# A change to a kernel

A Trainium2 kernel in Tile. Each change is traced through the code before it is run; then its result is given, and at the end why.

## The inputs

From the reference program:

~~~python
D_MODEL = 1024
BATCH = 1
SEQ = 256
DEPTH = 2
DEC_BATCH = 1
DEC_SEQ = 1024
PAST_LEN = 256
GRID_W = 64
EPS = 1e-6
QBLOCK = 128
ROPE_BASE = 10000.0
H_A = 8
NOPE_DIM = 64
ROPE_DIM = 32
V_DIM = 64
QK_DIM = NOPE_DIM + ROPE_DIM
Q_RANK = 256
KV_RANK = 128
W_A = H_A * V_DIM
H_B = 4
DH_B = 128
W_B = H_B * DH_B
CHUNK = 64
W_C = 512
CONV_W = 3
H_D = 8
DH_D = 64
W_D = H_D * DH_D
WIN_R = 8
WIN_C = 16
EVEN_SPLITS = (Q_RANK, KV_RANK, ROPE_DIM, W_A, W_B, W_B, W_B, 2 * H_B, 2 * H_B, W_B, W_B)
EVEN_IN = Q_RANK + KV_RANK + ROPE_DIM + W_A + 5 * W_B + 4 * H_B
ODD_SPLITS = (W_C, W_C, W_C, W_C, W_D, W_D, W_D, W_D)
ODD_IN = 4 * W_C + 4 * W_D
kernel_name = 'hybrid_mla_mlstm_conv_natten_diffusion_step'
~~~

The reference program's inputs, by name, type and shape:

~~~text
x_prompt: float32 [1, 256, 1024]
x_sample: float32 [1, 1024, 1024]
c: float32 [1, 1024]
cache_mla_ckv: float32 [1, 1, 256, 128]
cache_mla_kpe: float32 [1, 1, 256, 32]
state_mlstm_C: float32 [1, 1, 2, 4, 128, 128]
state_mlstm_n: float32 [1, 1, 2, 4, 128]
state_mlstm_m: float32 [1, 1, 2, 4]
cache_na_k: float32 [1, 1, 256, 8, 64]
cache_na_v: float32 [1, 1, 256, 8, 64]
c_ctx: float32 [1024]
norm_w: float32 [2, 1024]
ada_w: float32 [2, 1024, 3072]
ada_b: float32 [2, 3072]
ev_w_in: float32 [1, 1024, 3504]
ev_q_a_norm: float32 [1, 256]
ev_kv_a_norm: float32 [1, 128]
ev_w_q_b: float32 [1, 256, 768]
ev_w_kv_b: float32 [1, 128, 1024]
ev_q_norm: float32 [1, 96]
ev_k_norm: float32 [1, 96]
ev_b_i: float32 [1, 2, 4]
ev_b_f: float32 [1, 2, 4]
ev_h_norm: float32 [1, 512]
ev_w_out: float32 [1, 1024, 1024]
od_w_in: float32 [1, 1024, 4096]
od_conv_w: float32 [1, 3, 512]
od_conv_b: float32 [1, 512]
od_q_norm: float32 [1, 64]
od_k_norm: float32 [1, 64]
od_rpb: float32 [1, 8, 15, 31]
od_w_out: float32 [1, 1024, 1024]
~~~

## The kernel

This version passes the check below. Parts that the changes do not touch are left out, as marked.

~~~python
from contextlib import ExitStack, contextmanager
import numpy as np
import concourse.bass as bass
import concourse.tile as tile
from concourse import mybir
from concourse.masks import make_identity
F32 = mybir.dt.float32
F32R = mybir.dt.float32r
I32 = mybir.dt.int32
AF = mybir.ActivationFunctionType
ALU = mybir.AluOpType
AX = mybir.AxisListType
PSUM = bass.MemoryType.PSUM
DRAM = bass.MemoryType.DRAM
P = 128
D = 1024
KB = 8
TS, TP = 1024, 256
NT = TS + TP
NTILE = NT // P
GROUPS = [(0, 512), (512, 512), (1024, 256)]
EPS = 1e-6
NEG = -1.0e30
SMALL = 432
NQ = 80
FP = 7
# ... lines 27 to 37 stand in the diff
SMG = 4100
PRM = (2650, 3000)
PRL = (18650, 2700)
PRS = 4600
# ... lines 42 to 51 stand in the diff
DEV = 10800
STS = 800
AMS, EXS, SIDE0, MXS = (4300, 1950, 15500, (11850, 3100))
MODS = ((1, 3), (2, 2), (4, 2), (5, 3), (6, 3), (7, 1), (8, 1), (9, 2), (10, 4), (12, 1), (13, 2))
def f(ap):
    return ap.bitcast(F32)
class Rows:
    def __init__(self, tiles):
        self.tiles = tiles
    def __getitem__(self, at):
        p, k, c = at
# ... lines 63 to 66 left out
    def pair(pool, name, groups=3):
# ... lines 68 to 70 left out
class Kern:
# ... lines 72 to 80 left out
    def last(self, engine):
        return next(i for i in reversed(self.nc.cur_bb.bb.instructions) if i.engine == engine)
    @contextmanager
    def chained(self, *engines):
        cur = self.nc.cur_bb
        traced, last = cur.bb.instructions, {}
# ... lines 87 to 91 left out
        for i in traced[start:]:
            if i.engine in engines:
                if i.engine in last:
                    self.tc.add_manual_dep(i, last[i.engine], info, reason="chained")
                last[i.engine] = i.name
# ... lines 97 to 115 left out
    def split_w(self, src, n, short=False, tag="w"):
        nc, wp = self.nc, self.wp
        st = wp.tile([P, n], F32, name=tag + "s", tag=tag + "s")
        nc.sync.dma_start(st, src)
        hi = wp.tile([P, n], F32R, name=tag + "h", tag=tag + "h")
        lo = wp.tile([P, n], F32R, name=tag + "l", tag=tag + "l")
        nc.scalar.activation(hi, st, AF.Copy)
# ... lines 123 to 141 left out
    def consts(self, cp):
        nc, I = self.nc, self.I
        self.ident = cp.tile([P, P], F32, name="ident")
        make_identity(nc, self.ident)
# ... lines 146 to 166 left out
    def main(self, ctx):
        tc, nc, I, O = self.tc, self.nc, self.I, self.O
        cp = ctx.enter_context(self.pool(name="const", bufs=1))
        dp = ctx.enter_context(self.pool(name="dram", bufs=1, space=DRAM))
        self.cp, self.dp = cp, dp
        self.consts(cp)
        self.d_q = dp.tile([8, 2, 96, NT], F32, name="d_q")
        self.d_k = dp.tile([8, 2, 96, 1536], F32, name="d_k")
        self.d_V = dp.tile([8, P, 12, P], F32, name="d_V")
# ... lines 176 to 181 stand in the diff
        self.d_mix1 = dp.tile([8, P, NT], F32, name="d_mix1")
        am = [cp.tile([P, KB, 2], F32, name=f"am{l}") for l in range(2)]
        bm = [cp.tile([P, KB, 2], F32, name=f"bm{l}") for l in range(2)]
        gm = [cp.tile([P, KB, 2], F32, name=f"gm{l}") for l in range(2)]
        self.am, self.bm, self.gm = am, bm, gm
        self.layer0()
        if self.upto >= 4:
            self.layer1()
    def layer0(self):
        nc, I = self.nc, self.I
        with ExitStack() as ps, ExitStack() as hs:
            hp = hs.enter_context(self.pool(name="h0", bufs=1, side="left"))
            hh, hl = Rows.pair(hp, "h", 2)
            with ExitStack() as ls:
                with self.pool(name="small", bufs=1, side="right") as sp:
                    with self.pool(name="smallw", bufs=1, side="right") as swp, \
                            self.pool(name="start", bufs=1, side="right") as xp:
                        with self.pool(name="mod", bufs=1, side="left") as mp, \
                                self.pool(name="psI", bufs=1, space=PSUM) as self.ps_i:
                            self.start(sp, swp, xp, mp, hp, hh, hl)
                        for x, t in zip("hl", (hh, hl)):
                            t.tiles.append(hp.tile([P, KB, TP], F32R, name=f"h{x}2", tag=f"h{x}2"))
                        self.ps_s = ps.enter_context(self.pool(name="ps0s", bufs=3, space=PSUM))
# ... lines 205 to 209 left out
                        self.at = 0
# ... lines 211 to 237 left out
    def mod_rows(self, ps, rows, tag, bufs=None):
        nc = self.nc
        for o in (0, 512):
            for c in range(2):
                pt = ps.tile([P, 512], F32, name=tag, tag=tag, bufs=bufs)
                for i in range(4):
                    nc.tensor.transpose(pt[:, i * P:(i + 1) * P], self.sil2[:, o // P + i, c:c + 1].to_broadcast([P, P]), self.ident)
                yield nc.scalar.activation, rows[c][:, o:o + 512], pt, AF.Copy
    def start(self, sp, wp, xp, mp, hp, hh, hl):
# ... lines 247 to 255 left out
        scr = hp.tile([P, 2, 1024], F32, name="sqs", tag="hh2")
        rows = hp.tile([P, 2, 1024], F32, name="silrow", tag="hl2")
        self.rrow = rrow = mp.tile([P, 1024], F32, name="rrow")
        acc = lambda: self.ps_i.tile([P, 512], F32, name="acc", tag="acc", bufs=6)
# ... lines 260 to 274 left out
        def rstd(os, sums, rps):
            nt = 2 * len(os)
            rs = xp.tile([P, 6], F32, name="rs_o", tag="rs_o")[:, :nt]
            yield from self.start_rstd(xp, rs, sums, nt)
            for i in range(0, nt, 4):
                rp, m = rps(), min(4, nt - i)
                for y in range(m):
                    nc.tensor.transpose(rp[:, y * P:(y + 1) * P], rs[:, i + y:i + y + 1].to_broadcast([P, P]), self.ident)
                nc.scalar.activation(rrow[:, os[0] + i * P:os[0] + (i + m) * P], rp[:, :m * P], AF.Copy)
# ... lines 284 to 286 left out
        def both(a, b, m):
# ... lines 288 to 304 left out
        with self.chained(E.PE, E.Activation, E.DVE, E.Pool):
# ... lines 306 to 309 left out
            copies = list(self.mod_rows(self.ps_i, [rows[:, c] for c in range(2)], "acc", 6))
            sums, sc = acc(), scale(0)
# ... lines 312 to 322 left out
            both(rstd((0, 256, 512), sums, acc), sc, 4)
# ... lines 324 to 330 left out
            for j in range(KB):
# ... lines 332 to 343 left out
                if j + 2 < KB:
                    both(bg, scale(j + 2), 4)
# ... lines 346 to 349 left out
                if j == 0:
                    ps = [acc() for _ in range(6)]
# ... lines 352 to 370 left out
    def start_rstd(self, pool, rs, sums, nt):
        nc = self.nc
        ss = pool.tile([P, 6], F32, name="rs_s", tag="rs_s")[:, :nt]
        v = sums[:, :2 * nt].rearrange("p (g y i) -> p g y i", y=2, i=2)
# ... lines 375 to 377 left out
        yield from self.rsqrt_steps(pool, rs, ss, D, nt)
# ... lines 379 to 384 left out
        hi, t = hh[:, k, o:o + n], t[:, :n]
        nc.scalar.activation(hi, t, AF.Identity, bias=bm)
        nc.scalar.activation(t, t, AF.Identity, bias=bm)
        nc.gpsimd.tensor_tensor(hl[:, k, o:o + n], t, f(hi), op=ALU.subtract)
    def start_end(self, sp, xp, hh, hl):
# ... lines 390 to 396 left out
        sums = self.ps_s.tile([P, 512], F32, name="ssq", tag="s")
# ... lines 398 to 404 left out
        for i in range(2):
            nc.tensor.transpose(rp[:, i * P:(i + 1) * P], rs[:, i:i + 1].to_broadcast([P, P]), self.ident)
# ... lines 407 to 411 left out
    def sq_add(self, pool, acc, x, k, n):
        nc = self.nc
        if k == 0:
            nc.scalar.activation(acc[:, :n], x, AF.Square)
        else:
            sq = pool.tile([P, 512], F32, name="sq", tag="sq", bufs=1)
            nc.scalar.activation(sq[:, :n], x, AF.Square)
            nc.gpsimd.tensor_tensor(acc[:, :n], acc[:, :n], sq[:, :n], op=ALU.add)
# ... lines 420 to 426 left out
    def mod_sums(self, junk, w, rows, j):
        nc = self.nc
        for b in range(2):
            for c in range(2):
                acc = self.mv[:, c, j:j + 1]
                nc.vector.tensor_tensor_reduce(out=junk, in0=w[b], in1=rows[c][:, 512 * b:512 * b + 512], scale=0.5,
                                               scalar=acc if b else 0.0, op0=ALU.mult, op1=ALU.add, accum_out=acc)
# ... lines 434 to 502 left out
    def small_out(self, sp):
# ... lines 504 to 524 left out
        for (o, n), wait in zip(GROUPS, SMW):
            nt = n // P
# ... lines 527 to 553 left out
        nc.vector.tensor_tensor(kg, kp, gkt.unsqueeze(1).to_broadcast([P, 12, 32]), op=ALU.mult)
# ... lines 555 to 564 left out
        nc.vector.tensor_tensor(self.GC, cos, gqt.unsqueeze(1).to_broadcast([P, 8, 32]), op=ALU.mult)
# ... lines 566 to 690 left out
    def drive(self, main, side):
        for c in side:
            at = self.at + c
            while self.at < at and next(main, self) is not self:
                pass
    def mlstm(self, mp, hh, hl, hs):
# ... lines 697 to 702 left out
        self.at = 0
# ... lines 704 to 715 left out
        def late(end=False):
# ... lines 717 to 720 left out
        at = [(u * 3 * KB * NT + (2 * x + 1) * 3 * KB * NT // (2 * c)) for u, c in MODS for x in range(c)]
# ... lines 722 to 750 left out
    def mlstm_ev(self, mp, h, u, ps, o, n):
        nc, H = self.nc, self.H[h]
        if u in "kv":
# ... lines 754 to 761 left out
                pt = self.ps_t.tile([P, 512], F32, name="pt", tag="t")
# ... lines 763 to 766 left out
            self.late.append((self.at + DEV, tr, None))
        elif u == "q":
            if o == 0:
                H["q"] = mp.tile([P, NT], F32, name="qT", tag="qT", bufs=1)
            nc.scalar.activation(H["q"][:, o:o + n], ps, AF.Copy)
# ... lines 772 to 786 left out
    def mlstm_side(self, mp, h):
        nc, I, O, H = self.nc, self.I, self.O, self.H[h]
        last = h == HB - 1
# ... lines 790 to 799 left out
        for d in range(2):
            msk = self.maskB if d else self.maskF
            for c0 in (0, 4, 8):
                nch = min(4, NTILE - c0)
                pt = self.ps_t.tile([P, 512], F32, name="pt", tag="t")
                for i in range(nch):
                    nc.tensor.transpose(pt[:, i * P:(i + 1) * P],
                                        self.a[:, 4 * d + h, c0 + i:c0 + i + 1].to_broadcast([P, P]), self.ident)
                with self.tc.issue_after(self.last(mybir.EngineType.DVE)):
# ... lines 809 to 823 left out
        for c in range(NTILE):
            with self.tc.issue_after(self.last(mybir.EngineType.Activation)):
# ... lines 826 to 838 left out
        st = []
        if last:
# ... lines 841 to 859 left out
        S = mp.tile([P, 2, NTILE], F32, name="S", tag="S", bufs=2)
        ssh = mp.tile([P, NTILE], F32, name="ssh", tag="ssh", bufs=2)
        rsh = mp.tile([P, NTILE], F32, name="rsh", tag="rsh", bufs=2)
        H.update(S=S, ssh=ssh)
        yield h, "q", 0
        X = {}
        def out(c):
            self.chunk_out(mp, H, X.pop(c), c)
            if c in (3, 7, 9):
                a, b = c // 4 * 4, c + 1
                self.rsqrt(mp, rsh[:, a:b], ssh[:, a:b], DB, b - a)
                eng = nc.vector if last and c == 9 else nc.gpsimd
                v = H["hs"][:, a:b, :]
                eng.tensor_tensor(v, v, rsh[:, a:b].unsqueeze(2).to_broadcast([P, b - a, P]), op=ALU.mult)
# ... lines 874 to 884 left out
        H["mix"] = mp.tile([P, NT], F32, name="mixh", tag="qT", bufs=1)
        for y, (o, n) in enumerate(GROUPS):
            self.late.append((self.at + MXS[0] + MXS[1] * y, lambda o=o, n=n: self.mlstm_mix(mp, h, o, n), (h, "o", o) if h else None))
    def mlstm_mix(self, mp, h, o, n):
        nc, H = self.nc, self.H[h]
        mix, w = H["mix"], H["w"][:, o:o + n]
        c0, nch = o // P, n // P
        pt = self.ps_t.tile([P, 512], F32, name="pt", tag="t")
        for c in range(c0, c0 + nch):
            nc.tensor.transpose(pt[:, (c - c0) * P:(c - c0 + 1) * P], H["hs"][:, c, :], self.ident)
        if o < TS:
            dst = mix[:, 0:TS].rearrange("p (j r c) -> p r j c", j=8, r=16, c=8)[:, o // 64:o // 64 + 8]
            sv = lambda t: t.rearrange("p (r j c) -> p r j c", r=8, j=8, c=8)
            nc.vector.tensor_tensor(dst, sv(pt[:, :n]), sv(w), op=ALU.mult)
        else:
            nc.vector.tensor_tensor(mix[:, o:o + n], pt[:, :n], w, op=ALU.mult)
            nc.sync.dma_start(self.d_mix[4 + h], mix)
    def state(self, mp, H, dst, d, h, c):
# ... lines 903 to 905 left out
        nc.scalar.activation(wv, H["vt"][:, c, :], AF.Copy, scale=self.wk[:, g, c:c + 1])
        yield
        ps = self.ps_s.tile([P, 512], F32, name="sps", tag="s")
# ... lines 909 to 911 left out
    def chunk_scores(self, mp, H, c):
        nc = self.nc
        am, S, win, enm = H["am"], H["S"], H["win"], H["enm"]
        t = slice(c * P, (c + 1) * P)
        ps = self.ps_s.tile([P, 512], F32, name="cps", tag="s")
# ... lines 917 to 919 left out
        for d in range(2):
            nc.vector.tensor_tensor_reduce(out=am[:, d, c, :], in0=ps[:, W:W + P], in1=am[:, d, c, :], scale=1.0,
                                           scalar=0.0, op0=ALU.mult, op1=ALU.add, accum_out=S[:, d, c:c + 1])
# ... lines 923 to 927 left out
        nc.vector.tensor_tensor(t1, t1, S[:, :, c], op=ALU.add)
        nc.vector.scalar_tensor_tensor(t1, t1, -1.0, t1, op0=ALU.mult, op1=ALU.max)
        nc.vector.tensor_tensor(t1, t1, enm[:, :, c], op=ALU.max)
        nc.vector.reciprocal(r, t1)
        nc.vector.tensor_tensor(s, r, win[:, :, c], op=ALU.mult)
        A1 = mp.tile([P, P], F32, name="A1", tag="A1", bufs=2)
        nc.scalar.activation(A1, am[:, 0, c, :], AF.Copy, scale=r[:, 0:1])
        nc.vector.scalar_tensor_tensor(A1, am[:, 1, c, :], r[:, 1:2], A1, op0=ALU.mult, op1=ALU.add)
        return [ps, s, A1]
    def chunk_tr(self, mp, x):
        nc = self.nc
        pt = self.ps_t.tile([P, 512], F32, name="pt", tag="t")
        nc.tensor.transpose(pt[:, 0:P], x[2], self.ident)
        AT = mp.tile([P, P], F32, name="AT", tag="AT", bufs=2)
        nc.scalar.activation(AT, pt[:, 0:P], AF.Copy)
        x.append(AT)
    def chunk_out(self, mp, H, x, c):
# ... lines 945 to 948 left out
        nc.scalar.activation(hs[:, c, :], ps[:, 0:P], AF.Copy, scale=s[:, 0:1])
# ... lines 950 to 953 left out
    def prep_start(self):
# ... lines 955 to 957 left out
        self.pw = {}
# ... lines 959 to 961 left out
    def prep_w(self, hf, z):
        I, pp = self.I, self.pwp
        shape = [P, 512] if z == "k" else [P, 2, 384]
        hi, lo = self.pw[hf, z] = [pp.tile(shape, F32R, name=f"w{z}{x}", tag=f"w{z}{x}") for x in "hl"]
# ... lines 966 to 970 left out
    def mla_prep(self, pp):
        stab = self.mlstm_stab()
        steps = [dict(hf=hf, z=z, t0=t0, nt=nt, toks=[]) for hf in range(2) for z, t0, nt in
                 (("k", 0, 4), ("k", 4, 4), ("k", 8, 4), ("q", 0, 4), ("q", 4, 4), ("q", 8, 2))]
        at, todo = self.at, []
        def push(t, fn, *a):
            todo.append((t, len(todo), fn, a))
        def stabs():
            with self.tc.issue_after(self.last(mybir.EngineType.DVE)):
                next(stab, None)
        def mm(s, x):
            (self.prep_k if s["z"] == "k" else self.prep_q)(pp, s, x)
            if x == s["nt"] - 1:
                (self.prep_k_out if s["z"] == "k" else self.prep_q_out)(pp, s)
                for h in range(4):
                    push(self.at + PRL[0] + PRL[1] * h, self.prep_head, pp, s, h)
                if s["hf"] == 0 and s["t0"] == 8:
                    self.prep_w(1, s["z"])
        t = at
        for s in steps:
            for x in range(s["nt"]):
                push(t, mm, s, x)
                t += PRM[0] if s["z"] == "k" else PRM[1]
        for x in range(22):
            push(at + PRS * (x + 1), stabs)
        done = set()
        while len(done) < len(todo):
            e = min((e for e in todo if e[1] not in done), key=lambda e: e[:2])
            done.add(e[1])
            if e[0] > self.at:
                yield e[0] - self.at
            e[2](*e[3])
    def prep_k(self, pp, s, x):
        nc = self.nc
        hf, i = s["hf"], s["t0"] + x
        wkh, wkl = self.pw[hf, "k"]
# ... lines 1007 to 1009 left out
        ps = self.ps_s.tile([P, 512], F32, name="pm", tag="s")
        a, b = ch[:, o * P:(o + 1) * P], cl[:, o * P:(o + 1) * P]
        nc.tensor.matmul(ps, a, wkh, start=True, stop=False)
        nc.tensor.matmul(ps, a, wkl, start=False, stop=False)
        nc.tensor.matmul(ps, b, wkh, start=False, stop=True)
        tok = pp.tile([P, 4, 96], F32, name="tok", tag="tok", bufs=PRB)
        V = pp.tile([P, 2, 4, 64], F32R, name="V", tag="V", bufs=3)
        pv = ps.rearrange("p (s h e) -> p s h e", s=2, h=4)
        pval = pv[:, 1].rearrange("p (a b) e -> p a b e", a=2)
        vhi, vlo = V[:, :, 1:3, :], V[:, :, 0:4:3, :]
# ... lines 1020 to 1026 stand in the diff
        nc.vector.tensor_reduce(s["ss"][:, x, :], sq, axis=AX.X, op=ALU.add)
        s["toks"].append(tok)
    def prep_k_out(self, pp, s):
        nc, t0, nt, toks, ss = self.nc, s["t0"], s["nt"], s["toks"], s["ss"]
        rk = pp.tile([P, 4, 4], F32, name="rk", tag="rk", bufs=2)
        nc.vector.tensor_tensor(ss, ss, self.sskp[:, t0:t0 + nt].unsqueeze(2).to_broadcast([P, nt, 4]), op=ALU.add)
        fl = lambda t: t[:, :nt].rearrange("p a b -> p (a b)")
        self.rsqrt(pp, fl(rk), fl(ss), 96.0, 4 * nt)
        for x in range(nt):
            kn = toks[x][:, :, 0:64]
            nc.gpsimd.tensor_tensor(kn, kn, rk[:, x, :].unsqueeze(2).to_broadcast([P, 4, 64]), op=ALU.mult)
            nc.gpsimd.tensor_tensor(toks[x][:, :, 64:96],
                                    self.krot[:, t0 + x, :].unsqueeze(1).to_broadcast([P, 4, 32]),
                                    rk[:, x, :].unsqueeze(2).to_broadcast([P, 4, 32]), op=ALU.mult)
    def prep_q(self, pp, s, x):
        nc = self.nc
        i = s["t0"] + x
        wqh, wql = self.pw[s["hf"], "q"]
        if x == 0:
            s["ss"] = pp.tile([P, 4, 4], F32, name="ssk", tag="ssk", bufs=2)
        ps = self.ps_s.tile([P, 512], F32, name="pm", tag="s")
# ... lines 1048 to 1054 left out
        nc.scalar.activation(tok, pv, AF.Copy)
# ... lines 1056 to 1059 left out
    def prep_q_out(self, pp, s):
        nc, t0, nt, toks = self.nc, s["t0"], s["nt"], s["toks"]
        rq = pp.tile([P, 4, 4], F32, name="rk", tag="rk", bufs=2)
        fl = lambda t: t[:, :nt].rearrange("p a b -> p (a b)")
        self.rsqrt(pp, fl(rq), fl(s["ss"]), 96.0, 4 * nt)
        for x in range(nt):
            i, q = t0 + x, toks[x]
            nc.vector.tensor_tensor(q, q, rq[:, x, :].unsqueeze(2).to_broadcast([P, 4, 96]), op=ALU.mult)
            tail = q[:, :, 64:96]
            if i < 8:
# ... lines 1070 to 1072 left out
                for y in range(2):
                    nc.gpsimd.tensor_tensor(v(u)[:, :, :, y, :], v(tail)[:, :, :, 1 - y, :],
                                            gs[:, :, y, :].unsqueeze(1).to_broadcast([P, 4, 2, 8]), op=ALU.mult)
                nc.gpsimd.tensor_tensor(tail, tail, self.GC[:, i, :].unsqueeze(1).to_broadcast([P, 4, 32]), op=ALU.mult)
                nc.gpsimd.tensor_tensor(tail, tail, u, op=ALU.add)
            else:
                nc.gpsimd.tensor_tensor(tail, tail, self.gqt.unsqueeze(1).to_broadcast([P, 4, 32]), op=ALU.mult)
    def prep_head(self, pool, s, h):
        nc = self.nc
        dst, vec = (self.d_k, self.vk) if s["z"] == "k" else (self.d_q, self.vq)
        n, o = s["nt"] * P, s["t0"] * P
        pt = self.ps_t.tile([P, 512], F32, name="pt", tag="t")
        for i, t in enumerate(s["toks"]):
            nc.tensor.transpose(pt[0:96, i * P:(i + 1) * P], t[:, h, :], self.ident)
        hi = pool.tile([96, 512], F32R, name="thi", tag="thi", bufs=2)
        lo = pool.tile([96, 512], F32R, name="tlo", tag="tlo", bufs=2)
        nc.scalar.activation(hi[:, :n], pt[0:96, :n], AF.Copy, scale=vec[0:96])
# ... lines 1090 to 1092 left out
    def load_split(self, pool, hi, lo, src, n):
        nc = self.nc
        st = pool.tile([P, 512], F32, name="lst", tag="lst", bufs=2)
        nc.sync.dma_start(st[:, :n], src)
        nc.scalar.activation(hi, st[:, :n], AF.Copy)
        nc.gpsimd.tensor_tensor(lo, st[:, :n], f(hi), op=ALU.subtract)
    def mla(self):
# ... lines 1100 to 1102 left out
        self.ps_a = self.pas.enter_context(self.pool(name="psAa", bufs=1, space=PSUM, side="right"))
        with ExitStack() as es:
            self.ps_x = es.enter_context(self.pool(name="psAx", bufs=3, space=PSUM))
            self.ps_v = es.enter_context(self.pool(name="psAv", bufs=1, space=PSUM))
            es.enter_context(self.mlas)
            hp, heads = es.enter_context(self.pool(name="mlah", bufs=1, side="left")), self.heads
            self.load_pair(hp, heads, 0)
            self.zo = hp.tile([P, 192], F32, name="zo")
            nc.gpsimd.memset(self.zo, 1.0)
            nc.gpsimd.memset(self.zo[:, 64:P], 0.0)
            groups, slots, avs, todo = [], [], {}, {}
            def at(s, fn, *a):
                todo.setdefault(s, []).append((fn, a))
            end = -AVGAP
# ... lines 1117 to 1122 stand in the diff
                    for x in range(nj):
# ... lines 1124 to 1130 stand in the diff
                    for c in range(G["nk"]):
                        e = max(e, G["first"] + c + LAG)
                        avs.setdefault(e, []).append((G, c))
# ... lines 1134 to 1142 stand in the diff
                    at(22 * h - 6, self.load_k, hp, heads, h + 1)
# ... lines 1144 to 1150 stand in the diff
            fill = iter(())
            with self.chained(E.PE, E.Activation, E.DVE, E.Pool):
                for s in range(min(todo), max(todo) + 1):
                    if 0 <= s < len(slots):
                        self.mla_score(hp, heads, *slots[s])
                    for m in MORD:
                        if m == "mla_lo" and 0 <= s - 1 < len(slots):
                            self.mla_lo(hp, *slots[s - 1])
                        if m == "mla_av":
                            for x in avs.get(s, []):
                                self.mla_av(heads, *x)
# ... lines 1162 to 1164 left out
                    if s == len(slots):
                        A = self.out_groups[0]
                        self.pre = self.ps_a.tile([P, 1536], F32, name="S", tag="S")[:, 0:512]
# ... lines 1168 to 1170 left out
                for _ in fill:
                    pass
            self.out0_mix(3, 0, 512, src=heads[7][4][:, 0:512])
            self.out0_mix(3, TS, 256, src=heads[7][4][:, TS:NT])
    def mla_start(self):
        nc = self.nc
        self.mlas, self.heads = ExitStack(), {}
        self.mlap = hp = self.mlas.enter_context(self.pool(name="mlaq", bufs=1, side="left"))
        self.kts = []
        self.load_head(None, self.heads, 0)
        nc.gpsimd.memset(f(self.kts[0][96:97, 0, :]), 1.0)
        self.ps_x = self.ps_s
        self.mla_shift(self.heads, dict(h=0, o=0, n=512, st=self.st0), "s")
    def load_k(self, hp, heads, h):
        k = self.kts[h % 3]
        if h < 3:
            self.nc.gpsimd.memset(f(k[96:97, 0, :]), 1.0)
        self.nc.sync.dma_start(f(k[0:96]), self.d_k[h].rearrange("x p c -> p x c"))
    def load_head(self, hp, heads, h):
        nc = self.nc
        q = self.mlap.tile([P, 2, NT], F32R, name="q", tag="q", bufs=2)
        if h == 0:
            self.kts += [self.mlap.tile([P, 2, 1536], F32R, name=f"k{x}") for x in range(3)]
            self.vts = [self.mlap.tile([P, 12, 192], F32R, name=f"Vh{x}") for x in range(2)]
# ... lines 1195 to 1197 left out
        V = self.vts[h % 2]
# ... lines 1199 to 1205 left out
        heads[h] = [q, k, V]
        if h < 2:
            self.load_V(h)
        if h > 0:
            self.load_pair(hp, heads, h)
    def load_V(self, h):
        c = 64 * (h % 2)
        self.nc.sync.dma_start(f(self.vts[h % 2][:, :, c:c + P]), self.d_V[h])
    def load_pair(self, hp, heads, h):
        nc = self.nc
        if h % 2 == 0:
            pair = [[hp.tile([P, n], F32, name=f"{t}{o}", tag=f"{t}{o}") for o, n in GROUPS] for t in ("pv", "pr", "ga")]
# ... lines 1218 to 1232 stand in the diff
                nc.tensor.matmul(S[:, c:c + n], q[0:96, 0, qt], k[0:96, 0, c:c + n], start=True, stop=True)
        else:
            for y in range(2):
                nc.tensor.matmul(S[:, y * 256:y * 256 + 256], q[0:96, 0, TS + y * P:TS + y * P + P], k[0:96, 0, 1280:1536],
                                 start=True, stop=True)
    def mla_first(self, mp):
        nc = self.nc
        qk = mp.tile([P, 2 * D], F32R, name="qk0", tag="silrow")
# ... lines 1241 to 1243 left out
        self.st0 = self.cp.tile([P, 4], F32, name="st0")
        st = self.cp.tile([P, 4, 3], F32, name="st03")
        for y in range(12):
            x, c = y // 3, y % 3 * 512
            n = min(512, 1280 - c)
            S = self.ps_s.tile([P, 512], F32, name="fs", tag="s")
            nc.tensor.matmul(S[:, :n], q[:, x * P:x * P + P], k[:, c:c + n], start=True, stop=True)
            nc.vector.tensor_reduce(st[:, x, y % 3:y % 3 + 1], S[:, :n], axis=AX.X, op=ALU.max, negate=True)
# ... lines 1252 to 1258 stand in the diff
        nc = self.nc
        n, o = G["n"], G["o"]
        pt = self.ps_x.tile([P, 512], F32, name="x", tag=tag)
        for x in range(n // P):
            nc.tensor.transpose(pt[:, x * P:(x + 1) * P], G["st"][:, x:x + 1].to_broadcast([P, P]), self.ident)
        nc.scalar.activation(heads[G["h"]][0][96:97, 0, o:o + n], pt[96:97, :n], AF.Copy)
    def mla_score(self, hp, heads, G, kc):
        nc = self.nc
        q, k = heads[G["h"]][0:2]
        n = G["n"]
        qs, c = slice(G["o"], G["o"] + n), slice((G["kb"] + kc) * P, (G["kb"] + kc + 1) * P)
        S = self.ps_x.tile([P, 512], F32, name="x", tag="x")
# ... lines 1271 to 1278 stand in the diff
        hi = hp.tile([P, 512], F32R, name="ph", tag="ph", bufs=PB)
        lo = hp.tile([P, 512], F32R, name="pl", tag="pl", bufs=PB)
        nc.scalar.activation(hi[:, :n], S[:, :n], AF.Exp)
        nc.scalar.activation(S[:, :n], S[:, :n], AF.Exp)
        G["p"][kc] = hi, lo, S
# ... lines 1284 to 1324 stand in the diff
            return
# ... lines 1326 to 1332 stand in the diff
            sv = lambda z: z.rearrange("p (r j c) -> p r j c", r=8, j=8, c=8)
            nc.gpsimd.tensor_tensor(dst, sv(v), sv(r), op=ALU.mult)
        else:
            nc.gpsimd.tensor_tensor(mix[:, TS:NT], v, r, op=ALU.mult)
            (nc.gpsimd if G["h"] == 7 else nc.sync).dma_start(self.d_mix[G["h"] // 2], mix)
    def out0_start(self, es):
        nc, cp = self.nc, self.cp
        self.osc = sc = cp.tile([P, KB], F32, name="sc0")
# ... lines 1341 to 1346 left out
        self.out_groups = [dict(o=o, n=n, ys=[], done=[0] * KB) for o, n in GROUPS]
    def out0_w(self, j, short=False):
        self.w0[j] = self.split_w(self.I["wout0"][j].rearrange("p k n -> p (k n)"), KB * P, short)
    def out0_mix_load(self, k, o, n, pool=None, src=None):
        pool = pool or self.mxp
        hi, lo = [pool.tile([P, n], F32R, name="mx" + x, tag=f"mx{x}{n}", bufs=KB if src is None or n == 512 else 1) for x in "hl"]
# ... lines 1353 to 1356 left out
    def out0_mix(self, k, o, n, pool=None, src=None):
        nc = self.nc
        if (k, o) not in self.mx:
            self.out0_mix_load(k, o, n, pool, src)
        hi, lo, src = self.mx[k, o]
        sc = self.osc[:, k:k + 1]
        nc.scalar.activation(hi[:, :n], src, AF.Copy, scale=sc)
        nc.vector.scalar_tensor_tensor(lo[:, :n], src, sc, f(hi[:, :n]), op0=ALU.mult, op1=ALU.subtract)
    def out0(self):
# ... lines 1366 to 1368 left out
        self.h1 = Rows.pair(h1p, "h1")
        self.np1 = self.qws.enter_context(self.pool(name="norm1", bufs=1, side="left"))
        with ExitStack() as es:
# ... lines 1372 to 1376 left out
            with self.pool(name="mix0c", bufs=1, side="left") as mxc:
                order = [(A, 0), (A, 1), (C, 0), (C, 1)] + [(G, j) for j in range(2, KB) for G in (A, C)]
                for G, j in order:
                    ps = self.out0_mm(G, j)
                    if (G, j) == (A, 0):
                        for k in OUTK[:-1]:
                            self.out0_mix(k, TS, 256, mxc)
                    if G is C:
                        self.out0_w((j + 2) % KB, j < 2)
# ... lines 1386 to 1388 left out
                    if G is A and j == KB - 1:
                        for k in OUTK:
                            self.out0_mix_load(k, 512, 512)
                for k in OUTK:
                    self.out0_mix(k, 512, 512)
            self.qwp = self.qws.enter_context(self.pool(name="qw", bufs=1, side="left"))
            pss = []
            for j in range(KB):
                pss.append(self.out0_mm(B, j))
                with self.tc.issue_after(self.last(E.PE)):
# ... lines 1399 to 1410 left out
                if j + 2 < KB:
                    self.out0_w(j + 2)
# ... lines 1413 to 1435 left out
    def out0_ev(self, op, G, j, ps):
# ... lines 1437 to 1439 left out
        if j == 0:
            G["acc"] = pool.tile([P, n], F32, name="acc" + x, tag="acc" + x)
# ... lines 1442 to 1445 left out
        self.sq_add(op, G["acc"], y, j, n)
        nc.sync.dma_start(self.d_y[j, :, o:o + n], y)
    def norm1_sums(self, G):
        nc, nt = self.nc, G["n"] // P
        sp = self.ps_n.tile([P, 512], F32, name="ssq", tag="n")
        for i in range(nt):
            nc.tensor.matmul(sp[:, i:i + 1], G["acc"][:, i * P:(i + 1) * P], self.ones[:, 0:1], start=True, stop=True)
        G["rs"] = rs = self.np1.tile([P, 4], F32, name="rs_o", tag="rs_o", bufs=2)
        ss = self.np1.tile([P, 4], F32, name="rs_s", tag="rs_s")
        nc.vector.tensor_copy(ss[:, :nt], sp[:, :nt])
        self.rsqrt(self.np1, rs[:, :nt], ss[:, :nt], D, nt)
    def norm1_rows(self, G):
        G["rp"] = rp = self.ps_n.tile([P, 512], F32, name="rsb", tag="n")
        for i in range(G["n"] // P):
            self.nc.tensor.transpose(rp[:, i * P:(i + 1) * P], G["rs"][:, i:i + 1].to_broadcast([P, P]), self.ident)
# ... lines 1461 to 1466 left out
        hi = hh[:, k, o:o + n]
        nc.vector.scalar_tensor_tensor(t, G["ys"][k], am, G["rp"][:, :n], op0=ALU.mult, op1=ALU.mult)
        nc.scalar.activation(hi, t, AF.Identity, bias=bm)
        nc.vector.scalar_tensor_tensor(hl[:, k, o:o + n], t, bm, f(hi), op0=ALU.add, op1=ALU.subtract)
    def layer1(self):
        tc, nc, I, O, cp = self.tc, self.nc, self.I, self.O, self.cp
        hh, hl = self.h1
        self.d_q1 = self.dp.tile([4, 2, P, NT], F32, name="d_q1")
        self.d_k1 = self.dp.tile([4, 2, P, 1536], F32, name="d_k1")
        self.d_V1 = self.dp.tile([4, P, 12, 2, P], F32, name="d_V1")
# ... lines 1477 to 1482 left out
        with ExitStack() as es:
# ... lines 1484 to 1487 left out
            with self.pool(name="psBn", bufs=2, space=PSUM) as self.ps_n:
                last = self.qkv_all(self.qkvp, hh, hl)
            self.qws.close()
            self.ps_o = es.enter_context(self.pool(name="psCo", bufs=1, space=PSUM))
            self.ps_s = es.enter_context(self.pool(name="psCs", bufs=1, space=PSUM))
            self.nah, self.namix = {}, {}
            with self.pool(name="conv", bufs=1, side="left") as np_, self.pool(name="w", bufs=2, side="left") as self.wp:
                for pr in range(4):
                    for x, _ in enumerate(self.conv_block(np_, hh, hl, pr)):
                        if (pr, x) == (0, 0):
                            self.qkv_out(self.qkvp, *last)
# ... lines 1499 to 1511 left out
    def qkv_all(self, ap, hh, hl):
# ... lines 1513 to 1517 left out
        for x, (pr, o, n) in enumerate(steps):
            late = {1: prev[0]} if o == 0 and prev else dict(zip((0, 2), prev)) if n == 512 else {}
# ... lines 1520 to 1525 left out
            if x in (0, 3, 6):
                self.qkv_w((0, 3, 6).index(x) + 1)
# ... lines 1528 to 1530 left out
    def qkv_w(self, pr):
# ... lines 1532 to 1537 left out
        for k in range(KB):
            st = wp.tile([P, N], F32, name="aws", tag="aws", bufs=2)
            nc.sync.dma_start(st, I["odA"][pr, :, k, :])
            nc.scalar.activation(wh[:, k, :], st, AF.Copy)
# ... lines 1542 to 1544 left out
    def na_ctx(self, ap, pr):
        nc, I = self.nc, self.I
        c = slice(TS, TS + 256)
        st = ap.tile([P, 256], F32, name="ctxk", tag="ctxk", bufs=1)
# ... lines 1549 to 1551 left out
        nc.scalar.activation(kh[:, 0:256], st, AF.Copy)
# ... lines 1553 to 1556 left out
        V = ap.tile([P, 4, 2, P], F32R, name="V4", tag="V4", bufs=2)
        for x in range(2):
            nc.sync.dma_start(sv[:, :, x, :], I["na_v"][2 * pr + x])
        nc.scalar.activation(V[:, 0:2, :, 0:64], sv, AF.Copy)
        nc.gpsimd.tensor_tensor(V[:, 0:2, :, 64:P], sv, f(V[:, 0:2, :, 0:64]), op=ALU.subtract)
        nc.sync.dma_start(self.d_V1[pr, :, 8:10], f(V[:, 0:2]))
    def qkv_mm(self, ap, hh, hl, pr, o, n, W):
        nc, O, N = self.nc, self.O, 384
        wh, wl = W
        nt = n // P
        raws = []
        ss = ap.tile([P, 4, 4], F32, name="ss4", tag="ss4", bufs=3)
        V = ap.tile([P, 4, 2, P], F32R, name="V4", tag="V4", bufs=2)
        for i in range(nt):
            t = slice(o + i * P, o + (i + 1) * P)
# ... lines 1572 to 1577 left out
            if (pr, o) == (0, 0) and i < 2:
                with self.tc.issue_after(self.last(mybir.EngineType.PE)):
                    self.norm1_rows(self.norm1_B) if i else self.norm1_sums(self.norm1_B)
            raw = ap.tile([P, 256], F32, name="raw4", tag="raw4", bufs=9)
            nc.scalar.activation(raw, ps[:, 0:256], AF.Copy)
            pv = ps[:, 256:384].rearrange("p (h e) -> p h e", h=2)
            nc.scalar.activation(V[:, i, :, 0:64], pv, AF.Copy)
# ... lines 1585 to 1598 left out
    def qkv_out(self, ap, pr, o, n, raws, ss):
        nc, O = self.nc, self.O
        nt = n // P
# ... lines 1602 to 1604 left out
        pt = [self.ps_t.tile([P, 512], F32, name="pt", tag="t") for _ in range(2)]
        for i in range(nt):
# ... lines 1607 to 1610 left out
            if o >= TS:
                nk = ap.tile([P, 2, 64], F32, name="nk", tag="nk", bufs=2)
# ... lines 1613 to 1667 left out
        hi = pool.tile([P, NT], F32R, name="ch", tag="ct", bufs=1)
        lo = pool.tile([P, NT + 4], F32R, name="cl", tag="cu", bufs=1)[:, 0:NT]
        nc.scalar.activation(hi, v, AF.Copy)
        nc.gpsimd.tensor_tensor(lo, v, f(hi), op=ALU.subtract)
# ... lines 1672 to 1684 left out
        hi, lo = self.mix1[k]
# ... lines 1686 to 1692 left out
        st = op.tile([P, 512], F32, name="ows", tag="ows", bufs=2)
# ... lines 1694 to 1697 left out
        st = self.w1[j, half]
# ... lines 1699 to 1701 left out
        nc.gpsimd.tensor_tensor(wl, st, f(wh), op=ALU.subtract)
# ... lines 1703 to 1815 left out
    def na_load(self, lp, h):
# ... lines 1817 to 1821 left out
        V = lp.tile([P, 12, P], F32R, name="nV", tag="nV", bufs=3)
# ... lines 1823 to 1844 left out
            s["st"] = pool.tile([P, 8], F32, name="nst", tag="nst", bufs=14)
# ... lines 1846 to 1868 left out
    def na_score(self, u, x, o, n):
# ... lines 1870 to 1872 left out
        u["S"][x] = ps = self.ps_mm.tile([P, 512], F32, name="mm", tag="mm")
# ... lines 1874 to 1880 left out
        self.nc.vector.tensor_reduce(u["st"][:, 0:1], u["S"][0][:, 0:256], axis=AX.X, op=ALU.max, negate=True)
    def na_uw(self, pool, u):
        st, p, nw = u["st"], u["p"], u["nw"]
        bo = 128 if u["t"] == 0 else (0 if u["t"] == 7 else 384)
        self.nc.vector.tensor_tensor_reduce(out=p[:, 256:256 + nw], in0=u["S"][1][:, :nw], in1=self.nah[u["h"]][4][:, bo:bo + nw],
                                            scale=-1.0, scalar=st[:, 0:1], op0=ALU.add, op1=ALU.min, accum_out=st[:, 1:2])
    def na_uexp(self, pool, u):
        st, nw = u["st"], u["nw"]
# ... lines 1889 to 1891 left out
        st, w = u["st"], u["p"][:, 256:256 + u["nw"]]
        self.nc.scalar.activation(w, w, AF.Exp, scale=-1.0, bias=st[:, 1:2], accum_out=st[:, 3:4])
    def na_nsum(self, pool, n):
        nc, st = self.nc, n["st"]
# ... lines 1896 to 1899 left out
        pt = pool.tile([P, 512], F32, name=tag, tag=tag)
        for y, st in enumerate(b["sts"]):
# ... lines 1902 to 1904 left out
        b, pt = self.nars.pop(0)
# ... lines 1906 to 1910 left out
        pt = self.ps_t.tile([P, 512], F32, name="pt", tag="t")
# ... lines 1912 to 1918 left out
        pt = self.na_tr(b, 0, 2)
# ... lines 1920 to 1923 left out
        hi, lo = b["ctx"]
        pc = b["pc"].rearrange("p (b q) -> p b q", b=2)
        nc.gpsimd.tensor_tensor(hi, pc, self.zero.unsqueeze(2).to_broadcast([P, 2, P]), op=ALU.add)
        nc.gpsimd.tensor_tensor(lo, pc, f(hi), op=ALU.subtract)
# ... lines 1928 to 1930 left out
        pt = self.na_tr(b, 256, m)
        hi, lo = [x[:, t % 4, s:s + m, :].rearrange("p b q -> p (b q)") for x in self.nap]
# ... lines 1933 to 1935 left out
        pt, hi, lo = b["win"]
        self.nc.vector.tensor_tensor(lo, pt, f(hi), op=ALU.subtract)
    def na_av(self, pool, c, PT):
        nc = self.nc
        h, t = c["h"], c["t"]
        V = self.nah[h][3]
# ... lines 1942 to 1944 left out
        av = self.ps_s.tile([P, 512], F32, name="av", tag="s")
# ... lines 1946 to 1962 left out
        def out():
            tmp = pool.tile([P, 512], F32, name="nat", tag="nat", bufs=1)
            rows, other = slice(64 * par, 64 * par + 64), slice(64 - 64 * par, 128 - 64 * par)
# ... lines 1966 to 1968 left out
            mix = self.namix[pr][1]
# ... lines 1970 to 1988 left out
def _window():
    r, c = np.arange(16)[:, None, None, None, None], np.arange(8)[None, :, None, None, None]
    d, kr, kc = (np.array([-1, 0, 1, -1, 0, 1])[None, None, :, None, None], np.arange(16)[None, None, None, :, None],
                 np.arange(8)[None, None, None, None, :])
    r0 = np.clip(r - 4, 0, 8)
# ... lines 1994 to 2002 left out
def layout(i):
# ... lines 2004 to 2018 left out
    small = np.concatenate([qa, kva, kpe, im, fm])
# ... lines 2020 to 2091 left out
~~~

## The check

Each version is built for the chip and then run in the instruction-level simulator with its race detector on. The run must end, and the outputs must be finite and agree with the reference within bounds. A version can fail by a data race, a semaphore race, a deadlock, NaN or inf, wrong values, a read of memory that it has not written, or a refusal by the build. The simulator fills memory that was never written with NaN and refuses most reads of bytes that still belong to an earlier tile. Tile gives a tile its slot at its first write; tiles of one tag take their slots in the order in which the code first writes them, while other ready work may be reordered; a deadlock over slots is found when the kernel is built.

## Change 1, to the kernel above

~~~diff
--- before.py
+++ after.py
@@ -27,11 +27,13 @@
 BUD = 2600
 DBUD = 4100
 HB = 4
-MAHEAD = {0: (12, 9, 7, 4), 512: (10, 8, 6, 4), 1024: (12,)}
-MSHIFT = {0: 2, 512: 2, 1024: 11}
-MIXAT = 37
+MAHEAD = {0: [12, 10, 7, 5], 512: [13, 7, 6, 4], 1024: [12]}
+MSHIFT = {0: 3, 512: 2, 1024: 10}
+LOADAT = 18
+MIXAT = 36
 N1H = {(0, 0, 2): (0,), (0, 0, 3): (1,), (0, TS, 0): (2,), (0, TS, 1): (3,), (1, 0, 0): (4,), (1, 0, 1): (5,), (1, 0, 2): (6,), (1, 0, 3): (7,)}
-NAT = 9
+NATS = [4, 10, 11]
+PBN = 4
 FILL = (1, 1, 1, 0, 0, 1, 1, 1, 1)
 SMW = (5000, 2400, 2000)
 SMT = 1850
@@ -42,10 +44,18 @@
 PRB = 14
 SEW = (0, 10000, 12000)
 OUTK = (4, 5, 6, 7, 0, 1, 2, 3)
-LAG = 5
+LAG = 4
 AVGAP = 3
-PB = LAG + 4
-MORD = ('load_head', 'out0_mix_load', 'out0_mix', 'out0_w', 'mla_av', 'mla_sums', 'mla_out', 'mla_lo', 'mla_min', 'mla_max', 'mla_shift', 'mla_gate', 'load_k', 'load_V')
+SUMAT = 1
+INVAT = 3
+COLAT = 3
+ROWAT = 2
+GATEAT = 12
+MINAT = 1
+COPYAT = 1
+OUTAT = 2
+PB = 6
+MORD = ['load_head', 'out0_mix', 'load_k', 'mla_min', 'out0_w', 'load_V', 'mla_av', 'mla_lo', 'mla_sums', 'mla_out', 'mla_inv', 'mla_cols', 'mla_copy', 'out0_mix_load', 'mla_gate', 'mla_shift', 'mla_rows', 'mla_max']
 DB = 128
 NORD = ('bw', 'sw', 'umax', 'gate', 'uw', 'todo1', 'bwlo', 'bctx', 'nsum', 'uexp', 'todo2', 'uwexp', 'bparts', 'sc')
 CHS = (2250, 1750, 650)
@@ -176,6 +186,8 @@
         self.d_ga = dp.tile([4, P, NT], F32, name="d_ga")
         self.d_w = dp.tile([P, NT], F32, name="d_w")
         self.d_mix = dp.tile([8, P, NT], F32, name="d_mix")
+        self.d_sum = dp.tile([24, 512], F32, name="d_sum")
+        self.d_inv = dp.tile([24, 512], F32, name="d_inv")
         self.d_rows = dp.tile([2, P, D], F32, name="d_rows")
         self.d_y = dp.tile([KB, P, NT], F32, name="d_y")
         self.d_gd = dp.tile([4, P, NT], F32, name="d_gd")
@@ -1020,7 +1032,7 @@
         nc.scalar.activation(tok[:, :, 0:64], pv[:, 0], AF.Copy)
         sq = pp.tile([P, 4, 64], F32, name="sqa", tag="sqa", bufs=2)
         nc.scalar.activation(sq, pv[:, 0], AF.Square)
-        nc.scalar.activation(f(vhi) if i == NAT else vhi, pval, AF.Copy)
+        nc.scalar.activation(f(vhi) if i in NATS else vhi, pval, AF.Copy)
         nc.vector.tensor_tensor(vlo, pval, f(vhi), op=ALU.subtract)
         nc.sync.dma_start(self.d_V[4 * hf:4 * hf + 4, :, i, :].rearrange("h p e -> p h e"),
                           f(V).rearrange("p a (b c) e -> p (a b) (c e)", b=2))
@@ -1117,6 +1129,7 @@
             for h in range(8):
                 for o, n in GROUPS:
                     G = dict(h=h, o=o, n=n, kb=0 if o < TS else 10, nk=10 if o < TS else 2, first=len(slots), p={})
+                    G["two"] = [c for c in range(G["nk"]) if G["kb"] + c not in NATS]
                     groups.append(G)
                     slots += [(G, c) for c in range(G["nk"])]
                     nj = 4 if o < TS else 1
@@ -1124,7 +1137,7 @@
                         m = G["first"] - MAHEAD[o][x]
                         if h or o:
                             at(m, self.mla_max, hp, heads, G, x)
-                            at(m + 1, self.mla_min, G, x)
+                            at(m + MINAT, self.mla_min, G, x)
                     if h or o:
                         at(G["first"] - MSHIFT[o], self.mla_shift, heads, G)
                     e = end + AVGAP
@@ -1134,9 +1147,13 @@
                         if len(avs[e]) == 2:
                             e += 1
                     end = max(x for x in avs)
-                    at(end, self.mla_sums, G)
-                    at(end + 1, self.mla_out, heads, G)
-                    at(end + 2, self.mla_gate, heads, G)
+                    at(end + SUMAT, self.mla_sums, G)
+                    at(end + COPYAT, self.mla_copy, hp, heads, G)
+                    at(end + OUTAT, self.mla_out, G)
+                    at(end + COPYAT + COLAT, self.mla_cols, hp, G)
+                    at(end + COPYAT + COLAT + INVAT, self.mla_inv, G)
+                    at(end + COPYAT + COLAT + INVAT + ROWAT, self.mla_rows, G)
+                    at(end + GATEAT, self.mla_gate, heads, G)
                 if h < 6:
                     at(end + 1, self.load_V, h + 2)
                 if h < 7:
@@ -1144,7 +1161,7 @@
                     at(22 * h, self.load_head, hp, heads, h + 1)
                 if h < 7:
                     k = (h + 4) % 8
-                    at(22 * h + 15, self.out0_mix_load, k, 0, 512)
+                    at(22 * h + LOADAT, self.out0_mix_load, k, 0, 512)
                     at(22 * h + MIXAT, self.out0_mix, k, 0, 512)
             at(132, self.out0_w, 0)
             at(143, self.out0_w, 1)
@@ -1218,15 +1235,16 @@
             for t, (o, n) in zip(pair[2], GROUPS):
                 nc.sync.dma_start(t, self.d_ga[h // 2][:, o:o + n])
             mix = hp.tile([P, NT], F32, name="mixa", tag="mixa")
+            small = [hp.tile([P, 512], F32, name=f"pw{o}", tag=f"pw{o}") for o in (0, 512)]
         else:
-            pair, mix = heads[h - 1][3:5]
-        heads[h] += [pair, mix]
+            pair, mix, small = heads[h - 1][3:6]
+        heads[h] += [pair, mix, small]
     def mla_max(self, hp, heads, G, x):
         nc = self.nc
         q, k = heads[G["h"]][0:2]
         if x == 0:
             G["st"] = hp.tile([P, 4], F32, name="st", tag="st", bufs=5)
-        G["S"] = S = self.ps_a.tile([P, 1536], F32, name="S", tag="S")
+        G["S", x] = S = self.ps_a.tile([P, 1536], F32, name="S", tag="S")
         if G["o"] < TS:
             qt = slice(G["o"] + x * P, G["o"] + x * P + P)
             for c, n in ((0, 512), (512, 512), (1024, 256)):
@@ -1252,7 +1270,7 @@
             yield 1500
         nc.vector.tensor_reduce(self.st0, st, axis=AX.X, op=ALU.min)
     def mla_min(self, G, x):
-        S, st = G["S"], G["st"]
+        S, st = G["S", x], G["st"]
         out, src = (st[:, x:x + 1], S[:, 0:1280]) if G["o"] < TS else (st[:, 0:2], S[:, 0:512].rearrange("p (a b) -> p a b", a=2))
         self.nc.vector.tensor_reduce(out, src, axis=AX.X, op=ALU.max, negate=True)
     def mla_shift(self, heads, G, tag="x"):
@@ -1271,8 +1289,8 @@
         nc.tensor.matmul(S[:, :n], k[0:97, 0, c], q[0:97, 0, qs], start=True, stop=False)
         nc.tensor.matmul(S[:, :n], k[0:96, 0, c], q[0:96, 1, qs], start=False, stop=False)
         nc.tensor.matmul(S[:, :n], k[0:96, 1, c], q[0:96, 0, qs], start=False, stop=True)
-        if kc == NAT:
-            p = hp.tile([P, 512], F32, name="p", tag="p", bufs=1)
+        if G["kb"] + kc in NATS:
+            p = hp.tile([P, 512], F32, name="p", tag="p", bufs=PBN)
             nc.scalar.activation(p[:, :n], S[:, :n], AF.Exp)
             G["p"][kc] = (p,)
             return
@@ -1284,41 +1302,69 @@
     def mla_lo(self, hp, G, kc):
         nc = self.nc
         n = G["n"]
-        if kc == NAT:
+        if kc not in G["two"]:
             return
         hi, lo, S = G["p"][kc]
         nc.vector.tensor_tensor(lo[:, :n], S[:, :n], f(hi[:, :n]), op=ALU.subtract)
-        if kc == 1:
-            G["acc"] = hp.tile([P, 512], F32, name="pacc", tag="pacc", bufs=2)
-        if kc > 0:
-            nc.gpsimd.tensor_tensor(G["acc"][:, :n], G["acc"][:, :n] if kc > 1 else f(G["p"][0][0][:, :n]), f(hi[:, :n]), op=ALU.add)
+        x = G["two"].index(kc)
+        if x == 1:
+            G["acc"] = hp.tile([P, 512], F32, name="pacc", tag="pacc", bufs=3)
+        if x > 0:
+            first = f(G["p"][G["two"][0]][0][:, :n])
+            nc.gpsimd.tensor_tensor(G["acc"][:, :n], G["acc"][:, :n] if x > 1 else first, f(hi[:, :n]), op=ALU.add)
     def mla_av(self, heads, G, kc):
         nc = self.nc
         n, V, y = G["n"], heads[G["h"]][2], G["h"] % 2
         if kc == 0:
-            G["av"] = [self.ps_v.tile([P, 512], F32, name=f"av{x}", tag=f"av{x}") for x in range(2)]
+            G["av"] = [self.ps_v.tile([P, 512], F32, name=f"av{x}", tag=f"av{x}") for x in range(2) if x or G["two"]]
         av, p, c = G["av"], G["p"][kc], G["kb"] + kc
         both, one = V[:, c, 64 * y:64 * y + P], V[:, c, 64 - 64 * y:192 - 64 * y]
-        if kc == NAT:
-            nc.tensor.matmul(av[1][:, :n], f(one), p[0][:, :n], start=False, stop=False)
+        if kc not in G["two"]:
+            nc.tensor.matmul(av[-1][:, :n], f(one), p[0][:, :n], start=(kc == 0), stop=(not G["two"] and kc == G["nk"] - 1))
             return
-        last = kc == (G["nk"] if G["nk"] <= NAT else NAT) - 1
-        nc.tensor.matmul(av[0][:, :n], both, p[0][:, :n], start=(kc == 0), stop=last)
+        nc.tensor.matmul(av[0][:, :n], both, p[0][:, :n], start=(kc == G["two"][0]), stop=(kc == G["two"][-1]))
         nc.tensor.matmul(av[1][:, :n], one, p[1][:, :n], start=(kc == 0), stop=False)
     def mla_sums(self, G):
         n, c = G["n"], 64 - 64 * (G["h"] % 2)
-        self.nc.tensor.matmul(G["av"][1][:, :n], self.zo[:, c:c + P], G["acc"][:, :n], start=False, stop=True)
-    def mla_out(self, heads, G):
+        if G["two"]:
+            self.nc.tensor.matmul(G["av"][1][:, :n], self.zo[:, c:c + P], G["acc"][:, :n], start=False, stop=True)
+    def mla_copy(self, hp, heads, G):
         nc = self.nc
         n, r0 = G["n"], 64 * (G["h"] % 2)
         mine, other = slice(r0, r0 + 64), slice(64 - r0, 128 - r0)
         G["pair"] = [t[G["o"] // 512] for t in heads[G["h"]][3]]
         v, r, _ = [t[mine] for t in G["pair"]]
-        a, b = G["av"]
-        nc.scalar.activation(v, a[other, :n], AF.Copy)
-        nc.scalar.activation(r, b[other, :n], AF.Copy)
+        if G["two"]:
+            nc.scalar.activation(v, G["av"][0][other, :n], AF.Copy)
+        else:
+            nc.scalar.activation(v, G["av"][0][mine, :n], AF.Copy)
+        if G["two"]:
+            nc.scalar.activation(heads[G["h"]][5][G["o"] // 512][mine], G["av"][1][mine, :n], AF.Copy)
+        nc.scalar.activation(r[0:1], G["av"][-1][64 - r0:65 - r0, :n], AF.Copy)
+        nc.sync.dma_start(self.d_sum[3 * G["h"] + G["o"] // 512:, :n][0:1], r[0:1])
+    def mla_cols(self, hp, G):
+        G["t"] = hp.tile([P, 4], F32, name="t4", tag="t4", bufs=4)
+        nt = G["n"] // P
+        self.nc.sync.dma_start(G["t"][:, :nt], self.d_sum[3 * G["h"] + G["o"] // 512, :G["n"]].rearrange("(p c) -> p c", c=nt))
+    def mla_out(self, G):
+        nc = self.nc
+        if not G["two"]:
+            return
+        n, r0 = G["n"], 64 * (G["h"] % 2)
+        mine = slice(r0, r0 + 64)
+        v, a = G["pair"][0][mine], G["av"][0]
         nc.vector.tensor_tensor(v, a[mine, :n], v, op=ALU.add)
-        nc.vector.tensor_tensor(v, b[mine, :n], v, op=ALU.add)
+    def mla_inv(self, G):
+        nc = self.nc
+        n, r0 = G["n"], 64 * (G["h"] % 2)
+        nt, t = n // P, G["t"]
+        nc.vector.reciprocal(t[:, :nt], t[:, :nt])
+        d = self.d_inv[3 * G["h"] + G["o"] // 512, :n]
+        nc.sync.dma_start(d.rearrange("(p c) -> p c", c=nt), t[:, :nt])
+    def mla_rows(self, G):
+        n, r0 = G["n"], 64 * (G["h"] % 2)
+        d = self.d_inv[3 * G["h"] + G["o"] // 512, :n]
+        self.nc.sync.dma_start(G["pair"][1][r0:r0 + 64], d.rearrange("(o n) -> o n", o=1).to_broadcast([64, n]))
     def mla_gate(self, heads, G):
         nc = self.nc
         if G["h"] % 2 == 0:
@@ -1326,7 +1372,8 @@
         n, o = G["n"], G["o"]
         v, r, ga = G["pair"]
         mix = heads[G["h"]][4]
-        nc.vector.reciprocal(r, r)
+        if G["two"]:
+            nc.gpsimd.tensor_tensor(v, v, heads[G["h"]][5][o // 512], op=ALU.add)
         nc.gpsimd.tensor_tensor(r, r, ga, op=ALU.mult)
         if o < TS:
             dst = mix[:, 0:TS].rearrange("p (j r c) -> p r j c", j=8, r=16, c=8)[:, o // 64:o // 64 + 8]
~~~

### Trace

1. The hunks in the diff's order.
 - Constants: MAHEAD, MSHIFT, MIXAT, LAG 5→4, PB 9→6, new PBN=4, NATS=[4,10,11] for NAT=9, new step offsets, MORD reordered with four new names.
 - `main`: DRAM tiles `d_sum`, `d_inv` [24,512].
 - `prep_k`: V tiles 4, 10, 11 keep an unrounded `vhi`.
 - `mla`: `G["two"]`, shifted steps for min, sums, copy, out, cols, inv, rows, gate, and LOADAT=18.
 - `load_pair`: tags `pw0`, `pw512` as `heads[h][5]`.
 - `mla_max`/`mla_min`: key `G["S", x]`.
 - `mla_score`: tag `p` with 4 buffers. `mla_lo`: `pacc` with 3 buffers.
 - `mla_av`: `av0` is skipped when `two` is empty; `mla_sums` then skips its matmul.
 - `mla_out` is split into copy, out, cols, inv and rows. `mla_gate` loses its reciprocal.

2. Is V consistent with the new chunk choice? For o<1024, kb=0, so `two`=[0,1,2,3,5,6,7,8,9]. For o=1024, kb=10, nk=2, so `two`=[]. For tiles 4, 10, 11 `f(vhi)` holds the full value and `vlo` is zero. Those tiles are used only by the branch `if kc not in G["two"]`, with `f(one)` and fp32 `p`. Tile 9 is rounded again and is now split. Every F32R read therefore meets a rounded tile.

3. Is the algebra complete? Take an even head, r0=0. `both` gives lo·ph in rows 0:64 and hi·ph in 64:128. `one` gives hi·pl in 0:64 and the sum of pl in 64:128. Chunk 4 adds V·p and its sum to `av[-1]`. `mla_sums` uses `zo[:, 64:192]`, that is zeros then ones, so the sum of `acc` reaches rows 64:128. Copy takes a[other], out adds a[mine], and gate adds the saved `av[1][mine]`: all three terms are present. For o=1024, `av[-1]` has V·p in mine and the full sum in other, and copy reads `av[0][mine]`, the same tile. The numbers agree.

4. Accumulation flags. Long group: `av0` starts at kc 0 and stops at 9; `av1` starts at 0, stays open through chunk 4, and closes in `mla_sums`. Short group: start at kc 0, stop at kc 1, both with `f(one)`. Each tag keeps its own bank, so one group's start does not clear the other's bits; the Trainium skill's PSUM page makes the zero region the whole bank.

5. The AV steps, run by hand. Head 0, o=0: c at step c+4, end=13. o=512: first=10, e starts at 16; steps 16,16,17,17,18,19,...,23, end=23. o=1024: 26,26, end=26. Head 1, o=0: 29,29,30,30,31,31,32,33,34,35, end=35. o=512: 38,38,39,39,40,...,45, end=45. o=1024: 48,48. It then repeats with period 22; head 7 ends at 180.

6. Can PB=6 lock up? Head 1 takes `ph` in slots 22,23,24,25,27,28,29. The seventh, at 29, needs the slot of c0, whose AV is in step 29. The exp on ScalarE waits for a PE matmul later in the same step. PE issues score 29, then AV c0. Between them MORD has no PE work from the printed functions. AV c0 needs only old `ph`, `pl` and the av banks, released by copy at 27 and earlier groups' reads. It does not need exp 29, so there is a stall and no cycle. Next: slot 30 needs AV 29, 31 needs 30, 37 needs 34, 39 needs 38, 44 needs 39, and 51 needs 51 again. `p`: slots 26,36,42,43, then 48 reuses the one freed at 31. `pacc` has three, at most two alive.

7. Readers of the av banks. Sums and copy at end+1, with sums earlier in MORD; out at end+2; the next group's first AV at end+3 or later. `G["pair"]` is set in copy before out. The slots are released in time.

8. Max and min. Maxima modulo 22 fall at 10,12,15,17 (next o=0), 19,3,4,6 (o=512), 8 (o=1024), all distinct. At step 4 `mla_min` for the step-3 maximum precedes `mla_max` in MORD, and the key `("S", x)` keeps them apart. Last minima at 22h-4, 22h+7, 22h+9; shifts at 22h-3, 22h+8, 22h+10; scores at 22h, 22h+10, 22h+20. Each shift has all its statistics.

9. The new DRAM round trip. Copy writes partition r0 of `pr` and stores `[1,n]` into row 3h+o//512, at most 23. `mla_cols` at end+4 reads that row as [128,nt], filling every entry used. `mla_inv` at end+7 inverts and stores. `mla_rows` at end+9 broadcasts to 64 partitions, replacing the sum row. Gate is at end+12. Writes and reads name the same tracked tiles in trace order, so Tile waits between them. A repeated source is permitted by the Trainium skill's DMA page. The partition-crossing ScalarE copies take a PSUM source, and `mla_out` has one PSUM input. The Pool add reads SBUF only.

10. Could the SP queue deadlock? `load_pair` for head 2, at step 22, loads `ga` into tiles that head 1's gate still reads, and that gate now depends on later SP transfers. SP is not in `chained`. The load lacks a slot and stays unready, while the d_sum, cols and rows transfers share none of its tiles and may go first. The gate then releases `ga`. Engine chains: DVE inv waits on copy, copy on sums, sums on Pool's `acc`; none waits on a later DVE or Pool item. No cycle follows.

11. `d_mix` reads. k=0 is loaded at 106, after head 1's TS gate at 60; k=1 at 128 after 104; k=2 at 150 after head 5's gate at 136+12=148. The margin is two steps, in the right order. Head 7's gate at 192 lies within `max(todo)`, and `out0_mix(3, ...)` follows the loop.

12. Reuse of pair tiles. `pv0` gate for head 1 is at 47; the next copy into it is at 58 (head 2, end 57). `pw0` likewise. TS: 60 against 71. Both halves of v, r and pw are written before the gate reads 128 partitions.

13. Space: pw +4 KiB, p +6, pacc +2, ph and pl −12, so only the tiny `t4` remains. The total cannot be formed.

14. Weighing: no certain fault was found. The riskiest new access is `mla_rows` with the gate behind it, while a `ga` load waits on SP; SP's absence from the chain and the unready load close it. The six-slot `ph` pool is second, closed by step 6. The remaining doubt is the slot schedule and the small space growth. The forecast is a pass.

Verdict before the run: it passes the check (chance of passing: 79 in 100).

### Result

The version passed the check. It also gave the right result on a Trainium2 chip.

## Why change 1 passed

A near version was refused by the build:

~~~text
ValueError: Not enough space for pool "mlah" with 69.03125 kb per partition, max_allocated=0 in MemoryType.SB. There was 66.53125 kb per partition left
  Pool allocated at kernel.py:1116
  line 2111, in kernel: program(tc, I, O)
  line 2010, in program: k.run()
  line 171, in run: with ExitStack() as ctx:
~~~

From that version to this one (the hunks that bear on the fault; 10 others are left out):

~~~diff
--- before.py
+++ after.py
@@ -28,10 +28,11 @@
 DBUD = 4100
 HB = 4
-MAHEAD = {0: (12, 9, 7, 4), 512: (10, 8, 6, 4), 1024: (12,)}
-MSHIFT = {0: 2, 512: 2, 1024: 11}
-MIXAT = 37
+MAHEAD = {0: [12, 10, 7, 5], 512: [13, 7, 6, 4], 1024: [12]}
+MSHIFT = {0: 3, 512: 2, 1024: 10}
+LOADAT = 18
+MIXAT = 36
 N1H = {(0, 0, 2): (0,), (0, 0, 3): (1,), (0, TS, 0): (2,), (0, TS, 1): (3,), (1, 0, 0): (4,), (1, 0, 1): (5,), (1, 0, 2): (6,), (1, 0, 3): (7,)}
-NATS = (9, 10, 11)
-PBN = 3
+NATS = [4, 10, 11]
+PBN = 4
 FILL = (1, 1, 1, 0, 0, 1, 1, 1, 1)
 SMW = (5000, 2400, 2000)
@@ -44,14 +45,16 @@
 SEW = (0, 10000, 12000)
 OUTK = (4, 5, 6, 7, 0, 1, 2, 3)
-LAG = 5
+LAG = 4
 AVGAP = 3
-SUMAT = 0
-INVAT = 5
-GATEAT = 9
+SUMAT = 1
+INVAT = 3
+COLAT = 3
+ROWAT = 2
+GATEAT = 12
 MINAT = 1
 COPYAT = 1
-OUTAT = 1
-PB = LAG + 4
-MORD = ('load_head', 'out0_mix_load', 'out0_mix', 'out0_w', 'mla_av', 'mla_sums', 'mla_lo', 'mla_copy', 'mla_out', 'mla_inv', 'mla_min', 'mla_max', 'mla_shift', 'mla_gate', 'load_k', 'load_V')
+OUTAT = 2
+PB = 6
+MORD = ['load_head', 'out0_mix', 'load_k', 'mla_min', 'out0_w', 'load_V', 'mla_av', 'mla_lo', 'mla_sums', 'mla_out', 'mla_inv', 'mla_cols', 'mla_copy', 'out0_mix_load', 'mla_gate', 'mla_shift', 'mla_rows', 'mla_max']
 DB = 128
 NORD = ('bw', 'sw', 'umax', 'gate', 'uw', 'todo1', 'bwlo', 'bctx', 'nsum', 'uexp', 'todo2', 'uwexp', 'bparts', 'sc')
@@ -1229,7 +1236,8 @@
                 nc.sync.dma_start(t, self.d_ga[h // 2][:, o:o + n])
             mix = hp.tile([P, NT], F32, name="mixa", tag="mixa")
+            small = [hp.tile([P, 512], F32, name=f"pw{o}", tag=f"pw{o}") for o in (0, 512)]
         else:
-            pair, mix = heads[h - 1][3:5]
-        heads[h] += [pair, mix]
+            pair, mix, small = heads[h - 1][3:6]
+        heads[h] += [pair, mix, small]
     def mla_max(self, hp, heads, G, x):
         nc = self.nc
~~~

The place that could most easily have broken is the SBUF space of pool `mlah`. `PB = 6` keeps it right.

Each [P, 512] F32 slot takes 2 KiB per partition. The printed tiles sum as follows:
- `ph` and `pl`: 12 each
- `p`, four slots: 8
- `pacc`, three slots: 6
- `pv`, `pr`, `ga`: 15
- `mixa`: 5
- `pw0` and `pw512`: 4
- `zo`: 0.75
- `st` and `t4`, nine slots padded to 32 bytes: 0.28125

The total is 63.03125.

The near version had `PB = LAG + 4` with `LAG = 5`, so nine slots each of `ph` and `pl`. It also had `PBN = 3` and no `pw` tiles. The same sum gives 69.03125, exactly the message's figure, against 66.53125 left. Going to six slots frees 12; the fourth `p` slot and the `pw` pair cost 6, a net fall of 6. If 66.53125 still holds here (likely, since no hunk printed adds to another SBUF pool), 3.5 remains.

The cost of `PB = 6` is tighter reuse. In slot 29 the exp waits for the AV of chunk 0, which PE issues later in the same step and which needs nothing from that exp. That is a stall, not a cycle. The deciding rule is that a pool must fit in what is left; it comes from the message.

The trace in hindsight. The forecast was right. Steps 6 and 13 decided it. Step 13 netted +4, +6, +2 and −12 correctly against the passing kernel, leaving the 128 bytes of `t4`. Step 6 showed that six slots stall without a cycle.

Step 13 is false in "The total cannot be formed": the printed tiles give 63.03125 kb for `mlah`, and the same sum for the near version reproduces its message. Only the space left was not printed.

Step 10 rested on the rule stated in the check, that other ready work may be reordered, and did not show that the scheduler moves the later SP transfers ahead of the unready `ga` load here. The pass settles that doubt for this build, and the doubts over the slot schedule and space in step 14. The other recounted steps and numbers agree with the code.

To carry over. When a change adds tiles or slots to one pool and trims another tag's `bufs` to pay for them, add up the whole pool per partition, and then check by hand that each reuse of the fewer slots waits only on work that can proceed without it.
